# A change to a kernel

A Trainium2 kernel in raw Bass. Each change is traced through the code before it is run; then its result is given, and at the end why.

## The inputs

From the reference program:

~~~python
D_MODEL = 1024
BATCH = 1
SEQ = 256
DEPTH = 2
M_HEADS = 4
M_QK_DIM = 128
M_V_DIM = 256
M_QK_WIDTH = M_HEADS * M_QK_DIM
M_V_WIDTH = M_HEADS * M_V_DIM
M_CHUNK = 64
CONV_K = 4
A_Q_HEADS = 16
A_KV_HEADS = 4
A_HEAD_DIM = 64
A_GROUP = A_Q_HEADS // A_KV_HEADS
A_Q_WIDTH = A_Q_HEADS * A_HEAD_DIM
A_KV_WIDTH = A_KV_HEADS * A_HEAD_DIM
WINDOW = 128
N_BUCKETS = 32
MAX_DISTANCE = 128
D_FF = 4 * D_MODEL
EPS = 1e-6
IN_SIZES = (2 * M_QK_WIDTH, M_V_WIDTH, M_V_WIDTH, M_HEADS, M_HEADS,
            A_Q_WIDTH, A_KV_WIDTH, A_KV_WIDTH, D_MODEL, D_MODEL)
N_IN = sum(IN_SIZES)
DEPTH_2 = 1
HEAD_DIM = 64
N_HEADS_MOBA = 8
N_HEADS_SB = 8
W_MOBA = N_HEADS_MOBA * HEAD_DIM
W_SB = N_HEADS_SB * HEAD_DIM
MOBA_BLOCK = 256
MOBA_TOPK = 3
Q_CHUNK = 128
PEER_HEADS = 8
PEER_NKEYS = 128
PEER_N_EXPERTS = PEER_NKEYS * PEER_NKEYS
PEER_QDIM = 256
PEER_HALF = PEER_QDIM // 2
PEER_TOPK = 16
PEER_TOK_CHUNK = 128
RMS_EPS = 1e-6
IN_WIDTH = sum(IN_SPLITS)
_drawn_inputs = setup_inputs
def setup_inputs(seed=0):
    out = dict(first_inputs(seed))
    for name, value in second_inputs(seed + 1).items():
        if name != "x":
            out[name + "_2"] = value
    return out
def setup_inputs(seed=0):
    import zlib
    import numpy as np
    out = dict(_drawn_inputs(seed))
    spreads = {}
    factors = {'conv_b': 3.53,
     'b_igate': 64.0,
     'attn_sinks': 3.911,
     'norm1_g_2': 3.935,
     'norm2_g_2': 17.102,
     'final_norm_g_2': 27.971}
    for name, (base, spread) in spreads.items():
        noise = np.random.default_rng([zlib.crc32(name.encode()), seed]).standard_normal(out[name].shape)
        drawn = base * np.exp(spread * noise) if base else spread * noise
        out[name] = __import__('jax').numpy.asarray(drawn.astype(out[name].dtype))
    for name, factor in factors.items():
        out[name] = (out[name] * factor).astype(out[name].dtype)
    return out
~~~

## The kernel

This version passes the check below. Parts that the changes do not touch are left out, as marked.

~~~python
from contextlib import ExitStack, contextmanager
import numpy as np
import concourse.bass as bass
from concourse import mybir
F32 = mybir.dt.float32
F32R = mybir.dt.float32r
U32 = mybir.dt.uint32
I32 = mybir.dt.int32
ALU = mybir.AluOpType
ACT = mybir.ActivationFunctionType
X = mybir.AxisListType.X
P = 128
D, SEQ, DEPTH = 1024, 256, 2
TT = SEQ // P
KT = D // P
# ... lines 16 to 19 left out
A_HEADS, A_KV, A_DH = 16, 4, 64
# ... lines 21 to 26 left out
H2, DH2 = 8, 64
W2 = H2 * DH2
P_HEADS, P_KEYS, P_TOP = 8, 128, 16
HP = 2 * P_HEADS
SLOTS = P_HEADS * P_TOP
# ... lines 32 to 40 left out
def route_after(g):
    first = {1: 3, 2: 11}.get(g, P_TOP * (g - 2) + 4)
# ... lines 43 to 50 left out
SIGNALS = {
# ... lines 52 to 70 left out
    "ak_part": "keys of a head are in place", "scores_done": "queries times keys", "mx_ready": "with their bias, and the largest",
    "negm_ready": "minus the maximum", "sink_diff": "the sink's exponent", "sink_exp": "its exp",
    "probs_ready": "exp of the logits, with sums", "denom": "the sum with the sink", "rinv_ready": "one over it",
    "probs_turned": "the weights are transposed, in PSUM", "pT_ready": "and in memory", "pv_done": "times the values",
    "ha_ready": "a tile of the output",
    "g_sig": "a branch's gate", "y_ready": "the sum of the branches", "y_hi": "its rounded part", "y_lo": "and the rest",
    "ff_turned": "the first of the MLP's middle, transposed, in PSUM", "ff_sq": "squares of the MLP's middle", "ff_hi": "their rounded part",
    "ff_lo": "and the rest", "mlp_added": "a part of the MLP is on the residual stream",
    "g_loaded": "a norm's weights are here", "x_fin": "the first block's output",
# ... lines 80 to 86 stand in the diff
    "query_in": "and in memory", "query_done": "half of a tile's first queries", "half_sum": "TensorE is through with the first half of the last sum",
    "x_scaled": "a half of the last tile times the norm's weights", "ms_sum": "the last tile's mean square with eps",
    "half_ready": "the first half of the last tile of the result", "other_half_ready": "the other half",
    "keys_loaded": "sub-keys are here", "keys_turned": "transposed, in PSUM", "keys_ready": "and in memory",
    "iota": "0 .. 15", "rank_done": "scores of a head's sub-keys", "rank_ready": "in memory",
    "top8": "the best eight", "top8_at": "where they are", "top8_out": "the scores without them", "next8": "the next eight",
    "next8_at": "where they are", "top_f": "places as floats", "cand": "sums of the best of both halves",
    "pos_i": "places in both halves", "pos_f": "as floats", "pick": "one-hot", "picked": "times the sub-keys' numbers",
    "both_f": "the sub-keys' numbers", "expert_f": "the experts' numbers", "expert_ready": "as indices",
# ... lines 96 to 135 left out
    for name, i, _ in layer_units():
        if name in f_in:
            out.append(f_unit(of["w_in"][l], f_in[name] + 256 * i))
        elif name in t_in:
# ... lines 140 to 142 left out
        elif name in f_of:
# ... lines 144 to 154 left out
    for name, i, _ in second_units():
        if name in f_in:
            out.append(f_unit(w, f_in[name] + 256 * i))
        elif name in t_in:
# ... lines 159 to 199 left out
    def mark(self, name, key=0, by=1):
        assert (name, self.scope, key) not in self.where, (name, key)
        self.total[name] = self.total.get(name, 0) + by
        self.where[name, self.scope, key] = self.total[name]
        return by
    def at(self, name, key=0, scope=None):
        return self.known.where[name, self.scope if scope is None else scope, key] if self.known else 1
# ... lines 207 to 213 left out
def build(nc, A, out, known):
    counts = Counts(known)
    ctx = ExitStack()
    at, mark = counts.at, counts.mark
    S = {name: ctx.enter_context(nc.semaphore(name)) for name in SIGNALS}
    with ctx:
# ... lines 220 to 225 left out
        xb_hi, xb_lo = sb("xb_hi", [P, KT, SEQ], F32R), sb("xb_lo", [P, KT, SEQ], F32R)
# ... lines 227 to 268 left out
        mo = view("mo", o, TT * D).rearrange("p (t d) -> p t d", t=TT)
# ... lines 270 to 284 left out
        att = [ctx.enter_context(nc.psum_tensor(f"att{b}", [P, 512], F32)) for b in range(4)]
# ... lines 286 to 300 left out
            return arena[:, used[name][0] + at:used[name][0] + at + size]
        moba_bias = area("bias", 0, H2 * 384).rearrange("p (h c) -> p h c", h=H2)
        g_row = area("bias", H2 * 384, D)
        g_mlp, g_next = area("mo", 0, D), area("mo", D, D)
# ... lines 305 to 311 stand in the diff
        stay, stop, left = (area("ak", i * 768, 768).rearrange("p (h c) -> p h c", h=2) for i in range(3))
        raw_keys = mo.rearrange("p t d -> p (t d)").rearrange("p (h n) -> p h n", h=HP)
        keys = aq.rearrange("p k t -> p (k t)").rearrange("p (h n) -> p h n", h=HP)
        queries = area("ga", 0, HP * SEQ).rearrange("p (h t) -> p h t", h=HP)
# ... lines 316 to 345 left out
        def unit_dma(sp, u):
            g = counts.unit(u)
            src = A["units2"][u * P:(u + 1) * P, :] if counts.scope == "second" else A["units"][counts.scope, u * P:(u + 1) * P, :]
            if USER[g] is not None:
                sp.wait_ge(S["lo_ready"], USER[g] + 1)
            sp.dma_start(raw[SLOT[g]], src).then_inc(S[f"w_loaded{SLOT[g]}"], mark(f"w_loaded{SLOT[g]}", u, 16))
        def sync_program(sp):
# ... lines 353 to 358 left out
            for l in range(DEPTH):
                counts.scope = l
                for u, unit in enumerate(units):
# ... lines 362 to 369 left out
                    elif unit == ("wo", 0, "T"):
                        sp.wait_ge(S["turned"], at("turned", ("hm", KT - 1)))
# ... lines 372 to 380 left out
            for u, unit in enumerate(units2):
# ... lines 382 to 384 left out
                elif unit == ("mix", 0, "T"):
                    sp.wait_ge(S["x_lo"], at("x_lo", ("y2", KT - 1)))
# ... lines 387 to 390 left out
            sp.wait_ge(S["pair_done"], at("pair_done", STEPS[-1]))
# ... lines 392 to 398 left out
        def split_hi(act, u):
# ... lines 400 to 404 left out
            nc.scalar.copy(w_hi[:, s, :], raw[s]).then_inc(S["hi_ready"], 1)
        def split_lo(dve, u):
            s = SLOT[counts.unit(u)]
            dve.wait_ge(S["hi_ready"], counts.unit(u) + 1)
            nc.vector.tensor_tensor(w_lo[:, s, :], raw[s], w_hi[:, s, :].bitcast(F32), ALU.subtract).then_inc(S["lo_ready"], 1)
        def passes(out_, lh, ll, rh, rl, first, last):
# ... lines 411 to 419 stand in the diff
                    m = passes(banks[0][:, n_ * SEQ:(n_ + 1) * SEQ], h[:, k, n_ * P:(n_ + 1) * P],
                               lw[:, k, n_ * P:(n_ + 1) * P], xh[:, k, :], xl[:, k, :], k == 0, k == 7)
            m.then_inc(S["unit_done"], mark("unit_done", key))
        def unit_y(banks, s, xh, xl, key, turned=None):
            h, lw = whi(s, "F"), wlo(s, "F")
            for b in range(2):
                for n_ in range(2):
# ... lines 427 to 433 stand in the diff
        def unit_v(banks, s, xh, xl, key):
            h, lw = whi(s, "F"), wlo(s, "F")
            for t in range(TT):
                for k in range(8):
                    tok = slice(t * P, (t + 1) * P)
                    m = passes(banks[0][:, t * 256:(t + 1) * 256], xh[:, k, tok], xl[:, k, tok],
                               h[:, k, :], lw[:, k, :], k == 0, k == 7)
            m.then_inc(S["unit_done"], mark("unit_done", key))
        def half_t(banks, s, xh, xl, t, k0, first, last, ks=range(4)):
            h, lw = whi(s, "T"), wlo(s, "T")
            tok = slice(t * P, (t + 1) * P)
# ... lines 445 to 448 left out
        def by_tile(pe, operands, ua, k0, first, last, tag, between=lambda t: None, normed=None):
            for t in range(TT):
                for n_, u in enumerate((ua, ua + 1)):
                    b, s, xh, xl = operands(u, t == 0)
                    if normed:
                        pe.wait_ge(S["x_lo"], at("x_lo", (normed, t, n_)))
                    half_t(b, s, xh, xl, t, k0[n_], first[n_], last[n_], range(3))
                    if n_ == 1:
                        between(t)
                    m = half_t(b, s, xh, xl, t, k0[n_], first[n_], last[n_], range(3, 4))
                    if t == 0:
# ... lines 460 to 467 stand in the diff
        eps_d, eps_v, idle, zero_all, idle_dve = small[:, 240:242], small[:, 242:250], small[:, 251:252], small[:, 252:253], small[:, 253:254]
        junk = hn
        def norm_act(act, tag, t):
            if tag == "mix" and counts.scope == 0:
                act.wait_ge(S["x_loaded"], at("x_loaded", t, "start"))
            elif tag in ("mix", "fin"):
                before = counts.scope - 1 if tag == "mix" else DEPTH - 1
                act.wait_ge(S["mlp_added"], at("mlp_added", (1, t), before))
# ... lines 476 to 490 left out
        def norm_dve(dve, tag, t, g):
            dve.wait_ge(S["rstd_ready"], at("rstd_ready", (tag, t)))
            nc.vector.scalar_tensor_tensor(hn[:, t, :], x_res[:, t, :], rstd[:, t:t + 1], g, ALU.mult, ALU.mult).then_inc(
                S["hn_ready"], mark("hn_ready", (tag, t)))
        def tile_pe(pe, tag, t):
            pe.wait_ge(S["hn_ready"], at("hn_ready", (tag, t)))
            for k in range(KT):
                m = nc.tensor.transpose(att[2 * t + k // 4][:, (k % 4) * P:(k % 4 + 1) * P], hn[:, t, k * P:(k + 1) * P], ident[:])
                if k % 4 == 3:
                    m.then_inc(S["turned"], mark("turned", (tag, t, k // 4)))
        def tile_act(act, dst_hi, tag, t):
            for b in range(2):
                act.wait_ge(S["turned"], at("turned", (tag, t, b)))
                nc.scalar.copy(dst_hi[:, 4 * b:4 * b + 4, t * P:(t + 1) * P], att[2 * t + b][:].rearrange("p (k n) -> p k n", k=4)).then_inc(
                    S["x_hi"], mark("x_hi", (tag, t, b)))
        def tile_dve(dve, dst_hi, dst_lo, tag, t, halves=range(2)):
            for b in halves:
                dve.wait_ge(S["x_hi"], at("x_hi", (tag, t, b)))
                nc.vector.tensor_tensor(dst_lo[:, 4 * b:4 * b + 4, t * P:(t + 1) * P], att[2 * t + b][:].rearrange("p (k n) -> p k n", k=4),
                                        dst_hi[:, 4 * b:4 * b + 4, t * P:(t + 1) * P].bitcast(F32), ALU.subtract).then_inc(
                    S["x_lo"], mark("x_lo", (tag, t, b)))
        def turn_pe(pe, src, tag, ready, kts=KT):
            for t in range(TT):
                pe.wait_ge(S[ready[t][0]], at(*ready[t]))
                for k in range(kts):
                    m = nc.tensor.transpose(att[k // 2][:, (k % 2) * SEQ + t * P:(k % 2) * SEQ + (t + 1) * P],
                                            src(k, t), ident[:])
                    if t == TT - 1:
                        m.then_inc(S["turned"], mark("turned", (tag, k)))
        def turn_act(act, dst_hi, tag, scale, kts=KT):
            for k in range(kts):
                act.wait_ge(S["turned"], at("turned", (tag, k | 1)))
                ps = att[k // 2][:, (k % 2) * SEQ:(k % 2 + 1) * SEQ]
                nc.scalar.activation(dst_hi[:, k, :], ps, ACT.Copy, scale=scale(k)).then_inc(S["x_hi"], mark("x_hi", (tag, k)))
        def turn_dve(dve, dst_hi, dst_lo, tag, scale, kts=KT):
            for k in range(kts):
                dve.wait_ge(S["x_hi"], at("x_hi", (tag, k | 1)))
                ps = att[k // 2][:, (k % 2) * SEQ:(k % 2 + 1) * SEQ]
                nc.vector.scalar_tensor_tensor(dst_lo[:, k, :], ps, scale(k), dst_hi[:, k, :].bitcast(F32),
                                                   ALU.mult, ALU.subtract).then_inc(S["x_lo"], mark("x_lo", (tag, k)))
# ... lines 531 to 535 left out
        mx, negm, sums, esink, rinv = (small[:, 60 + 8 * i:68 + 8 * i] for i in range(5))
# ... lines 537 to 563 left out
        def layer_pe(pe, l):
            def step(u, first_time=True):
# ... lines 566 to 574 left out
                xh, xl = (xb_hi, xb_lo) if name in ("bm", "wo", "down") else (xa_hi, xa_lo)
# ... lines 576 to 622 left out
            def scores(j):
                if j == 0:
                    pe.wait_ge(S["num_ready"], at("num_ready", (3, 1)))
                    emptied(pe, "ak", 0)
                    emptied(pe, "aq", 3)
                else:
                    pe.wait_ge(S["pT_ready"], at("pT_ready", (j - 1, 2)))
                for g in range(GROUP):
                    h = GROUP * j + g
                    q, k_ = aq[:, h // 2, :], ak[:, h % 2, j, :]
                    nc.tensor.matmul(att[0][:, g * P:(g + 1) * P], q[:, 0:P], k_[:, 0:P], start=True, stop=True)
                    m = nc.tensor.matmul(att[1 + g // 2][:, (g % 2) * SEQ:(g % 2 + 1) * SEQ], q[:, P:2 * P], k_[:, :],
                                         start=True, stop=True)
                m.then_inc(S["scores_done"], mark("scores_done", j))
# ... lines 637 to 642 left out
            def pv(j):
# ... lines 644 to 648 left out
                v0, v1 = av[:, 0, j * A_DH:(j + 1) * A_DH], av[:, 1, j * A_DH:(j + 1) * A_DH]
# ... lines 650 to 659 left out
            def turn_ha():
                pe.wait_ge(S["x_lo"], at("x_lo", ("hm", KT - 1)))
# ... lines 662 to 664 left out
                    tile_pe(pe, "mix", 0)
            if l == 0:
                tile_pe(pe, "mix", 0)
            for u, (name, i, kind) in enumerate(units):
# ... lines 669 to 672 left out
                            lambda t: tile_pe(pe, "mix", 1) if t == 0 else None, "mix")
# ... lines 674 to 680 left out
                else:
                    b, s, xh, xl = step(u)
# ... lines 683 to 734 left out
        def layer_act(act, l):
# ... lines 736 to 778 left out
            def probs_take(j):
                if j >= 1:
                    act.wait_ge(S["pv_done"], at("pv_done", j - 1))
                for c in range(3):
                    act.wait_ge(S["probs_turned"], at("probs_turned", (j, c)))
                    nc.scalar.copy(pT[:, c, :, :], att[c][:].rearrange("p (h k) -> p h k", h=GROUP)).then_inc(
                        S["pT_ready"], mark("pT_ready", (j, c)))
# ... lines 786 to 788 left out
            def take(name, i):
# ... lines 790 to 810 left out
                elif name == "up":
                    k0 = 4 * (i // 2 % 2) + 2 * (i % 2)
# ... lines 813 to 826 left out
            tile_act(act, xa_hi, "mix", 0)
            split_hi(act, 2)
            norm_act(act, "mix", 1)
            tile_act(act, xa_hi, "mix", 1)
# ... lines 831 to 900 left out
        def layer_dve(dve, l):
# ... lines 902 to 984 left out
            def logits(j):
# ... lines 986 to 993 left out
                for t in range(TT):
                    for g in range(GROUP):
                        h = GROUP * j + g
                        if t == 0:
                            dst, b, src = lg[:, g, 0:P], bias[:, h, P:2 * P], att[0][:, g * P:(g + 1) * P]
                        else:
                            dst, b = lg[:, g, P:3 * P], bias[:, h, :]
                            src = att[1 + g // 2][:, (g % 2) * SEQ:(g % 2 + 1) * SEQ]
# ... lines 1002 to 1024 left out
            def take(name, i):
# ... lines 1026 to 1043 left out
                elif name in ("bm", "ba"):
# ... lines 1045 to 1050 left out
                    if name == "ba":
# ... lines 1052 to 1055 left out
                        nc.vector.tensor_tensor(xb_lo[:, 2 * i:2 * i + 2, :], y, xb_hi[:, 2 * i:2 * i + 2, :].bitcast(F32),
                                                    ALU.subtract).then_inc(S["y_lo"], mark("y_lo", i))
# ... lines 1058 to 1061 left out
                elif name == "up":
                    k0 = 4 * (i // 2 % 2) + 2 * (i % 2)
# ... lines 1064 to 1075 left out
            def ff_rest(i):
                k0 = 4 * (i // 2 % 2) + 2 * (i % 2)
                dve.wait_ge(S["ff_hi"], at("ff_hi", i))
                nc.vector.tensor_tensor(xb_lo[:, k0:k0 + 2, :], sq[:, 2 + i % 2, :].rearrange("p (n t) -> p n t", n=2),
                                            xb_hi[:, k0:k0 + 2, :].bitcast(F32), ALU.subtract).then_inc(
# ... lines 1081 to 1095 left out
            tile_dve(dve, xa_hi, xa_lo, "mix", 0)
# ... lines 1097 to 1100 left out
            tile_dve(dve, xa_hi, xa_lo, "mix", 1)
# ... lines 1102 to 1170 left out
        def layer_pool(pool, l):
# ... lines 1172 to 1175 left out
            for k in range(4):
                pool.wait_ge(S["silu_sig"], at("silu_sig", k))
                for kk in (2 * k, 2 * k + 1):
                    nc.gpsimd.tensor_tensor(qk[:, kk, :], qk[:, kk, :], sig[:, kk, :], ALU.mult).then_inc(
# ... lines 1180 to 1190 left out
            nc.gpsimd.tensor_tensor(n_ms, n_rec, n_rec, ALU.mult).then_inc(S["num_norm"], mark("num_norm", 0))
            pool.wait_ge(S["num_norm"], at("num_norm", 0))
            nc.gpsimd.tensor_tensor(n_ms, n_ms, n_ss, ALU.mult).then_inc(S["num_norm"], mark("num_norm", 1))
# ... lines 1194 to 1199 left out
        def start_pool(pool):
# ... lines 1201 to 1214 left out
            nc.gpsimd.tensor_scalar(neg_sink, neg_sink, -1.0, None, ALU.mult).then_inc(
# ... lines 1216 to 1239 left out
        for i in range(4):
            BEFORE2["gb2", i] = [("ga2", i)]
# ... lines 1242 to 1244 left out
        BY_DVE2 = {"yab", "mix"}
        def emptied2(eng, name, i):
            eng.wait_ge(S["emptied_dve" if name in BY_DVE2 else "emptied_act"], at("emptied_dve" if name in BY_DVE2 else "emptied_act", (name, i)))
        PAIRS = H2 // 2
# ... lines 1249 to 1259 stand in the diff
                if first_time:
                    pe.wait_ge(S["lo_ready"], counts.unit(u) + 1)
                    for p in BEFORE2.get((name, i), []):
                        emptied2(pe, *p)
                    if (name, i) in (("mix", 0), ("mix", 1)):
                        pe.wait_ge(S["y_lo"], at("y_lo", 2 * i + 1))
                xh, xl = (xb_hi, xb_lo) if name in ("yab", "pq") else (xa_hi, xa_lo)
                return BANKS[name, i], SLOT[counts.unit(u)], xh, xl
            def scores(tag, p):
                q, k_ = (qa, ka) if tag == "m" else (qb, kb)
                emptied2(pe, "ka" if tag == "m" else "kb", p // 2)
                for e in range(2):
                    rows = slice(64 * e, 64 * e + 64)
                    nc.tensor.matmul(att[e][:, 0:P], q[rows, p, 0:P], k_[rows, p, 0:P], start=True, stop=True)
# ... lines 1274 to 1303 stand in the diff
                    for i in range(4):
                        m = nc.tensor.transpose(att[b][:, i * P:(i + 1) * P], raw_keys[:, 4 * b + i, :], ident[:])
                    m.then_inc(S["keys_turned"], mark("keys_turned", b))
            def queries_of(t, n_, ks):
                s = SLOT[QUERY0]
                h, lw, tok = whi(s, "F"), wlo(s, "F"), slice(t * P, (t + 1) * P)
                for k in ks:
                    if n_ == 0 and k % 4 == 0:
                        pe.wait_ge(S["x_lo"], at("x_lo", ("n2", t, k // 4)))
# ... lines 1313 to 1347 left out
            def other_queries(h):
                b, s, xh, xl = operands(at_unit2["pq", h])
                unit_f(b, s, xh, xl, ("u", at_unit2["pq", h]))
            def row_times_coefficient(n):
                t = n // SLOTS
                first, last = n % SLOTS == 0, n % SLOTS == SLOTS - 1
                if first and t == 0:
                    emptied2(pe, "mix", 3)
                elif first:
# ... lines 1357 to 1359 left out
                m = nc.tensor.matmul(row_sums[t][0][:], diag[n % 4], rows_ring[PLACE[n]][:, D:D + 512], start=first, stop=last)
                if n == ITEMS - 1:
                    m.then_inc(S["half_sum"], mark("half_sum"))
                nc.tensor.matmul(row_sums[t][1][:], diag[n % 4], rows_ring[PLACE[n]][:, D + 512:ROW], start=first,
# ... lines 1364 to 1369 stand in the diff
                    by_tile(pe, operands, u, (0, 4), (True, False), (False, True), "va",
                            lambda t: tile_pe(pe, "n1", 1) if t == 0 else None, "n1")
                elif (name, i) == ("mix", 2):
                    pe.wait_ge(S["keys_ready"], at("keys_ready", 3))
                    by_tile(pe, operands, u, (0, 4), (True, False), (False, True), "mix",
# ... lines 1375 to 1397 stand in the diff
            rank_keys(0, [1])
            rank_keys(1)
            for n in range(ITEMS):
                for h, before in QUERIES_BEFORE.items():
                    if n == before:
                        other_queries(h)
                    elif n == before + 2:
                        rank_keys(h)
                row_times_coefficient(n)
        def second_act(act):
            def unit(name, i):
                act.wait_ge(S["unit_done"], at("unit_done", ("u", at_unit2[name, i])))
            def weights(tag, p):
                if tag == "m":
                    act.wait_ge(S["pair_negm"], at("pair_negm", p))
                    for e in range(2):
                        for t in range(TT):
                            piece = lg2[:, e, 0:P] if t == 0 else lg2[:, e, P:3 * P]
                            last = (e, t) == (1, 1)
                            nc.scalar.activation(piece, piece, ACT.Exp, bias=negm2[:, 2 * t + e:2 * t + e + 1],
                                                     accum_out=sums2[:, 2 * t + e:2 * t + e + 1]).then_inc(
                                S["pair_probs" if last else "pair_part"], mark("pair_probs" if last else "pair_part", (tag, p) if last else (p, e, t)))
                else:
                    act.wait_ge(S["pair_scores"], at("pair_scores", (tag, p)))
                    if p >= 1:
                        act.wait_ge(S["pair_probs"], at("pair_probs", (tag, p - 1)))
                    for e in range(2):
                        nc.scalar.activation(stay[:, e, :], att[e][:, 0:384], ACT.Sigmoid, scale=-1.0).then_inc(
                            S["odds"], mark("odds", (p, e, 0)))
                        nc.scalar.activation(stop[:, e, :], att[e][:, 0:384], ACT.Sigmoid).then_inc(
                            S["odds"], mark("odds", (p, e, 1)))
            def probs_take(tag, p):
                n_ = STEPS.index((tag, p))
                if n_ >= 1:
                    act.wait_ge(S["pair_done"], at("pair_done", STEPS[n_ - 1]))
                for e in range(2):
# ... lines 1434 to 1439 stand in the diff
                    nc.scalar.copy(keys[:, 4 * b:4 * b + 4, :], att[b][:].rearrange("p (h n) -> p h n", h=4)).then_inc(
                        S["keys_ready"], mark("keys_ready", b))
            def first_take(i):
                act.wait_ge(S["query_done"], at("query_done", (0, i)))
                nc.scalar.copy(queries[:, i, 0:P], acc[i][:, i * SEQ:i * SEQ + P]).then_inc(S["query_in"], mark("query_in", i))
            def first_rank(i):
                act.wait_ge(S["rank_done"], at("rank_done", (0, 0, i)))
                nc.scalar.copy(rank[0][:, i, :], att[i][:, i * P:(i + 1) * P]).then_inc(S["rank_ready"], mark("rank_ready", (0, 0, i)))
# ... lines 1448 to 1470 left out
            def take(name, i):
                b = BANKS[name, i]
                two = b[0][:].rearrange("p (n t) -> p n t", n=2)
                if name in ("qa", "qb"):
                    unit(name, i)
                    q = qa if name == "qa" else qb
                    nc.scalar.mul(q[:, 2 * i:2 * i + 2, :], two, DH2 ** -0.5).then_inc(
                        S["emptied_act"], mark("emptied_act", (name, i)))
                elif name in ("ka", "kb"):
                    unit(name, i)
                    k_ = ka if name == "ka" else kb
                    nc.scalar.copy(k_[:, 2 * i:2 * i + 2, :], two).then_inc(S["emptied_act"], mark("emptied_act", (name, i)))
                elif name in ("va", "vb") and i == 1:
                    unit(name, i)
                    v = va if name == "va" else vb
                    for t in range(TT):
                        nc.scalar.copy(v[:, t, :], b[t][:]).then_inc(S["emptied_act"], mark("emptied_act", (name, t)))
# ... lines 1488 to 1492 left out
                elif name == "yab":
                    act.wait_ge(S["y_ready"], at("y_ready", i))
                    nc.scalar.copy(xa_hi[:, 2 * i:2 * i + 2, :], ga[:, 2 * i:2 * i + 2, :]).then_inc(S["y_hi"], mark("y_hi", i))
                elif (name, i) == ("pq", 0):
                    unit(name, i)
                    nc.scalar.copy(queries[:, 0:2, P:2 * P], two[:, :, P:2 * P]).then_inc(
                        S["emptied_act"], mark("emptied_act", (name, i)))
                elif name == "pq":
                    unit(name, i)
                    nc.scalar.copy(queries[:, 2 * i:2 * i + 2, :], two).then_inc(
# ... lines 1503 to 1507 left out
            norm_act(act, "fin", 1)
            tile_act(act, xa_hi, "n1", 0)
            norm_act(act, "n1", 1)
# ... lines 1511 to 1527 stand in the diff
                    split_hi(act, at_unit2["pq", 1])
                    tile_act(act, xb_hi, "n2", 0)
                    norm_act(act, "n2", 1)
            first_take(0)
            first_rank(0)
            tile_act(act, xb_hi, "n2", 1)
# ... lines 1534 to 1560 left out
            act.wait_ge(S["rstd_ready"], at("rstd_ready", ("last", 1)))
# ... lines 1562 to 1566 left out
        def second_dve(dve):
            def unit(name, i):
                dve.wait_ge(S["unit_done"], at("unit_done", ("u", at_unit2[name, i])))
            def logits(p):
# ... lines 1571 to 1581 left out
                nc.vector.tensor_scalar(negm2, mx2, -1.0, None, ALU.mult).then_inc(S["pair_negm"], mark("pair_negm", p))
            def sticks(p):
                dve.wait_ge(S["odds_masked"], at("odds_masked", (p, 3)))
                for e in range(2):
                    for c0, c1 in ((0, P), (P, 3 * P)):
                        nc.vector.tensor_tensor_scan(left[:, e, c0:c1 - 1][:, ::-1], stay[:, e, c0 + 1:c1][:, ::-1],
                                                         zero_all[:, 0:1].broadcast_to([P, c1 - c0 - 1]), 1.0, ALU.mult, ALU.add).then_inc(
                            S["left_ready"], mark("left_ready", (p, e, c0)))
                dve.wait_ge(S["left_ready"], at("left_ready", (p, 1, P)))
                dve.wait_ge(S["pair_turned"], at("pair_turned", ("m", PAIRS - 1, 1) if p == 0 else ("s", p - 1, 1)))
                nc.vector.tensor_tensor(lg2[:, :, :], stop[:, :, :], left[:, :, :], ALU.mult).then_inc(
                    S["pair_probs"], mark("pair_probs", ("s", p)))
            def weights(tag, p):
                if tag == "m":
# ... lines 1596 to 1617 stand in the diff
                    unit(name, i)
                    for n_, g in enumerate((ga, gb)):
                        piece = g[:, 2 * i:2 * i + 2, :]
                        if n_ == 0:
                            dve.wait_ge(S["emptied_act"], at("emptied_act", ("gb2", 3)))
                        nc.vector.tensor_tensor(piece, b[n_][:].rearrange("p (n t) -> p n t", n=2), piece, ALU.mult).then_inc(
                            S["emptied_dve" if n_ == 1 else "y_part"], mark("emptied_dve" if n_ == 1 else "y_part", (name, i)))
# ... lines 1625 to 1628 left out
                    nc.vector.tensor_tensor(xa_lo[:, 2 * i:2 * i + 2, :], y, xa_hi[:, 2 * i:2 * i + 2, :].bitcast(F32),
                                                ALU.subtract).then_inc(S["y_lo"], mark("y_lo", i))
# ... lines 1631 to 1636 left out
                nc.vector.tensor_tensor(piece, BANKS["mix", 2 * half][t][:], piece, ALU.add).then_inc(
                    S["emptied_dve"], mark("emptied_dve", ("mix", 2 * half + t)))
            def top_first(t, h, lists):
                for values, val, idx, key in lists:
                    nc.vector.max(val[:, 0:8], values).then_inc(S["top8"], mark("top8", (t, h, key)))
                for values, val, idx, key in lists:
                    dve.wait_ge(S["top8"], at("top8", (t, h, key)))
                    nc.vector.max_index(idx[:, 0:8], val[:, 0:8], values).then_inc(S["top8_at"], mark("top8_at", (t, h, key)))
                for values, val, idx, key in lists:
                    dve.wait_ge(S["top8_at"], at("top8_at", (t, h, key)))
                    nc.vector.match_replace(values, val[:, 0:8], values, LOWEST).then_inc(
                        S["top8_out"], mark("top8_out", (t, h, key)))
            def top_next(t, h, lists):
                for values, val, idx, key in lists:
                    dve.wait_ge(S["top8_out"], at("top8_out", (t, h, key)))
                    nc.vector.max(val[:, 8:16], values).then_inc(S["next8"], mark("next8", (t, h, key)))
                for values, val, idx, key in lists:
                    dve.wait_ge(S["next8"], at("next8", (t, h, key)))
                    nc.vector.max_index(idx[:, 8:16], val[:, 8:16], values).then_inc(
                        S["next8_at"], mark("next8_at", (t, h, key)))
            def route(g, part):
                t, h = g // P_HEADS, g % P_HEADS
                halves = [(rank[t][:, 2 * h + i, :], top_s[:, i, :], top_i[:, i, :], i) for i in range(2)]
                sums = [(cand.rearrange("p a b -> p (a b)"), best[:, g, :], pos, 2)]
# ... lines 1661 to 1668 left out
                elif part == 1:
# ... lines 1670 to 1672 left out
                    nc.vector.tensor_tensor(cand, top_s[:, 0, :].unsqueeze(2).broadcast_to([P, P_TOP, P_TOP]),
                                            top_s[:, 1, :].unsqueeze(1).broadcast_to([P, P_TOP, P_TOP]), ALU.add).then_inc(
# ... lines 1675 to 1679 left out
                else:
# ... lines 1681 to 1688 left out
                    for i in range(2):
                        nc.vector.tensor_tensor(pick[:, i], pos_f[:, i, :].unsqueeze(2).broadcast_to([P, P_TOP, P_TOP]),
                                                iota16.unsqueeze(1).broadcast_to([P, P_TOP, P_TOP]), ALU.is_equal).then_inc(
                            S["pick"], mark("pick", (t, h, i)))
                    dve.wait_ge(S["pick"], at("pick", (t, h, 1)))
                    for i in range(2):
                        nc.vector.tensor_tensor(pick[:, i], pick[:, i], top_f[:, i, :].unsqueeze(1).broadcast_to([P, P_TOP, P_TOP]),
                                                ALU.mult).then_inc(S["picked"], mark("picked", (t, h, i)))
# ... lines 1697 to 1699 left out
                    nc.vector.scalar_tensor_tensor(expert_f, both_f[:, 0, :], float(P_KEYS), both_f[:, 1, :], ALU.mult, ALU.add).then_inc(
# ... lines 1701 to 1706 left out
            def diff(g):
                nc.vector.tensor_scalar(weight[:, g * P_TOP:(g + 1) * P_TOP], best[:, g, :], best[:, g, 0:1], None,
                                        ALU.subtract).then_inc(S["best_diff"], mark("best_diff", g))
            def head_weights(g):
                dve.wait_ge(S["best_exp"], at("best_exp", g))
                nc.vector.reciprocal(wsum[:, g:g + 1], wsum[:, g:g + 1]).then_inc(S["wrec"], mark("wrec", g))
                dve.wait_ge(S["wrec"], at("wrec", g))
                w = weight[:, g * P_TOP:(g + 1) * P_TOP]
                nc.vector.tensor_scalar(w, w, wsum[:, g:g + 1], None, ALU.mult).then_inc(S["weighted"], 1)
# ... lines 1716 to 1726 left out
            def last_norm():
                dve.wait_ge(S["g_last_loaded"], at("g_last_loaded"))
                dve.wait_ge(S["rstd_ready"], at("rstd_ready", ("last", 0)))
                nc.vector.scalar_tensor_tensor(x_res[:, 0, :], x_res[:, 0, :], rstd[:, 0:1], g_last, ALU.mult, ALU.mult).then_inc(
                    S["final_ready"], mark("final_ready"))
            def last_tile():
# ... lines 1733 to 1740 left out
                for n_ in range(2):
                    half = slice(512 * n_, 512 * n_ + 512)
                    dve.wait_ge(S["x_peer"], at("x_peer", (1, n_)))
                    nc.vector.tensor_tensor(junk[:, 0, half], x_res[:, 1, half], g_last[:, half], ALU.mult).then_inc(
# ... lines 1745 to 1748 left out
                dve.wait_ge(S["rstd_ready"], at("rstd_ready", ("last", 1)))
                dve.wait_ge(S["x_scaled"], at("x_scaled", 0))
                nc.vector.tensor_scalar(x_res[:, 1, 0:512], junk[:, 0, 0:512], rstd[:, 1:2], None, ALU.mult).then_inc(
# ... lines 1752 to 1763 left out
            def x_fin(t):
                dve.wait_ge(S["g_loaded"], at("g_loaded", "fin", DEPTH - 1))
                dve.wait_ge(S["rstd_ready"], at("rstd_ready", ("fin", t)))
                nc.vector.scalar_tensor_tensor(x_res[:, t, :], x_res[:, t, :], rstd[:, t:t + 1], g_row, ALU.mult, ALU.mult).then_inc(
# ... lines 1768 to 1776 left out
            norm_dve(dve, "n1", 0, g_next)
            tile_dve(dve, xa_hi, xa_lo, "n1", 0)
            x_fin(1)
            norm_dve(dve, "n1", 1, g_next)
# ... lines 1781 to 1798 stand in the diff
            split_lo(dve, at_unit2["pq", 1])
            head_weights(0)
            for n in range(ITEMS):
                row_dot(n)
                if n < 2:
                    split_lo(dve, at_unit2["pq", 2 + n])
                for h, before in QUERIES_BEFORE.items():
                    if n == before + 5 and h + 2 < P_HEADS:
# ... lines 1807 to 1816 left out
        def second_pool(pool):
# ... lines 1818 to 1821 left out
            for t in range(TT):
                dst = dist_i[:, 0:P] if t == 0 else dist_i[:, P:3 * P]
                nc.gpsimd.iota(dst, pattern=[[1, P * (t + 1)]], base=-P * t, channel_multiplier=-1).then_inc(
# ... lines 1825 to 1828 left out
            for h in range(H2):
                nc.gpsimd.tensor_scalar(moba_bias[:, h, :], dist, 2.0 ** (-8.0 * (h + 1) / H2), None, ALU.mult).then_inc(
# ... lines 1831 to 1839 left out
            for p in range(PAIRS):
                pool.wait_ge(S["left_one"], at("left_one", 3 * P - 1))
                pool.wait_ge(S["odds"], at("odds", (p, 1, 1)))
# ... lines 1843 to 1876 left out
        def _(sp):
            sync_program(sp)
        @block.gpsimd
        def _(pool):
# ... lines 1881 to 1887 left out
        def _(act):
# ... lines 1889 to 1895 left out
        def _(dve):
# ... lines 1897 to 1903 left out
        def _(pe):
# ... lines 1905 to 1912 left out
def kernel(**inputs):
# ... lines 1914 to 1923 left out
    for _ in range(2):
        nc = bacc.Bacc("TRN2", target_bir_lowering=False, num_devices=1)
        A = {n[3:]: nc.dram_tensor(n, a.shape, F32, kind="ExternalInput").ap() for n, a in arrays.items()}
# ... lines 1927 to 1930 left out
~~~

## The check

Each version is built for the chip and then run in the instruction-level simulator with its race detector on. The run must end, and the outputs must be finite and agree with the reference within bounds. A version can fail by a data race, a semaphore race, a deadlock, NaN or inf, wrong values, a read of memory that it has not written, or a refusal by the build. The simulator fills memory that was never written with NaN and refuses most reads of bytes that still belong to an earlier tile. The race detector takes semaphore waits and drains, with what follows from them, as order. Queue order serves between TensorE's matmuls and transposes, except in the row-tile case below; on another engine it does not order a compute instruction's write after an earlier compute instruction's read, whatever the distance. It also counts as data races, when nothing orders them, two engines on one PSUM bank and 32-partition quadrant, reads included; two matmuls from different row tiles of one tiling mode into one bank and quadrant; and two Pool instructions in which different Q7 cores both read or both write the same 16 partitions, the cores being counted from each operand's start partition. A wait on an engine's compute instruction covers its earlier compute instructions. Most reads of SBUF or PSUM bytes last written under another tensor's name are refused, padding included.

## Change 1, to the kernel above

~~~diff
--- before.py
+++ after.py
@@ -80,7 +80,7 @@
     "dist": "a step of the distances", "alibi": "a head's slope times distance", "moba_bias": "without the future",
     "left_one": "nothing is broken off in front of the last key", "pair_scores": "queries times keys",
     "pair_mx": "with their bias, and the largest", "pair_negm": "minus the maximum", "pair_part": "an exp",
-    "pair_probs": "all weights of a pair", "pair_rinv": "one over their sums", "odds": "the odds to stop at a key or pass it",
+    "pair_probs": "all weights of a pair", "pair_rinv": "one over their sums", "pair_scaled": "the weights times that", "odds": "the odds to stop at a key or pass it",
     "odds_masked": "without the future", "left_ready": "what is left of the stick", "pair_turned": "weights transposed, in PSUM",
     "pair_pT": "and in memory", "pair_done": "times the values", "y_part": "the first of two steps into memory",
     "y_ready2": "a pair's output is in memory",
@@ -305,7 +305,6 @@
         qa, ka = aq[:, 0:4, :], aq[:, 4:8, :]
         qb, kb = qk[:, 0:4, :], qk[:, 4:8, :]
         va, vb = (area("mv", i * TT * W2, TT * W2).rearrange("p (t v) -> p t v", t=TT) for i in range(2))
-        ya, yb = (mo[:, i, :].rearrange("p (t v) -> p t v", t=TT) for i in range(2))
         lg2 = area("mqk", 0, 768).rearrange("p (h c) -> p h c", h=2)
         pT2 = area("mqk", 768, 768).rearrange("p (h c k) -> p h c k", h=2, c=3)
         dist_i, dist = area("mqk", 768, 384).bitcast(I32), area("mqk", 1536, 384)
@@ -411,9 +410,11 @@
             nc.tensor.matmul(out_, lh, rh, start=first, stop=False)
             nc.tensor.matmul(out_, ll, rh, start=False, stop=False)
             return nc.tensor.matmul(out_, lh, rl, start=False, stop=last)
-        def unit_f(banks, s, xh, xl, key, turned=None):
+        def unit_f(banks, s, xh, xl, key, turned=None, between=lambda: None):
             h, lw = whi(s, "F"), wlo(s, "F")
             for n_ in range(2):
+                if n_ == 1:
+                    between()
                 for k in range(8):
                     if turned and n_ == 0:
                         nc.tensor.wait_ge(S["x_lo"], at("x_lo", (turned, k | 1)))
@@ -427,7 +428,7 @@
                     for k in range(4):
                         kk = 4 * b + k
                         if turned and n_ == 0:
-                            nc.tensor.wait_ge(S["x_lo"], at("x_lo", (turned, kk | 1)))
+                            nc.tensor.wait_ge(S["x_lo"], at("x_lo", (turned, kk)))
                         m = passes(banks[b][:, n_ * SEQ:(n_ + 1) * SEQ], h[:, kk, n_ * P:(n_ + 1) * P],
                                    lw[:, kk, n_ * P:(n_ + 1) * P], xh[:, kk, :], xl[:, kk, :], k == 0, k == 3)
             m.then_inc(S["unit_done"], mark("unit_done", key))
@@ -460,8 +461,10 @@
                         m.then_inc(S["tile_done"], mark("tile_done", (tag, n_)))
                     else:
                         m.then_inc(S["unit_done"], mark("unit_done", ("u", u)))
-        def unit_t(banks, s, xh, xl, k0, first, last, key):
+        def unit_t(banks, s, xh, xl, k0, first, last, key, between=lambda: None):
             for t in range(TT):
+                if t == 1:
+                    between()
                 m = half_t(banks, s, xh, xl, t, k0, first, last)
             m.then_inc(S["unit_done"], mark("unit_done", key))
         ssq, rstd = small[:, 0:2], small[:, 2:4]
@@ -1249,11 +1252,9 @@
         FIRST_ATT = 3
         STEPS = [(tag, p) for tag in "ms" for p in range(PAIRS)]
         mx2, negm2, sums2, rinv2 = (small[:, 100 + 4 * i:104 + 4 * i] for i in range(4))
-        def pair_at(u):
+        def scored_at(u):
             n_, odd = divmod(u - FIRST_ATT, 2)
-            if not 0 <= n_ < len(STEPS):
-                return False, None, None
-            return odd == 0, STEPS[n_], STEPS[n_ - 1] if n_ else None
+            return STEPS[n_] if odd == 0 and 0 <= n_ < len(STEPS) else None
         def second_pe(pe):
             def operands(u, first_time=True):
                 name, i, kind = units2[u]
@@ -1274,30 +1275,29 @@
                     m = nc.tensor.matmul(att[e][:, P:3 * P], q[rows, p, P:2 * P], k_[rows, p, :], start=True, stop=True)
                 m.then_inc(S["pair_scores"], mark("pair_scores", (tag, p)))
             def turned(tag, p):
-                pe.wait_ge(S["pair_probs"], at("pair_probs", (tag, p)))
-                if (tag, p) != STEPS[0]:
-                    pe.wait_ge(S["y_ready2"], at("y_ready2", STEPS[STEPS.index((tag, p)) - 1]))
+                if tag == "m":
+                    pe.wait_ge(S["pair_scaled"], at("pair_scaled", (p, 1)))
+                else:
+                    pe.wait_ge(S["pair_probs"], at("pair_probs", (tag, p)))
                 for e in range(2):
                     for c in range(3):
                         m = nc.tensor.transpose(att[2 + e][:, c * P:(c + 1) * P], lg2[:, e, c * P:(c + 1) * P], ident[:])
                     m.then_inc(S["pair_turned"], mark("pair_turned", (tag, p, e)))
             def product(tag, p):
                 v = va if tag == "m" else vb
+                n_ = STEPS.index((tag, p))
                 emptied2(pe, "va" if tag == "m" else "vb", 1)
                 pe.wait_ge(S["pair_pT"], at("pair_pT", (tag, p, 1)))
+                if n_ >= 1:
+                    pe.wait_ge(S["x_lo"], at("x_lo", ("y2", n_ - 1)))
                 for e in range(2):
                     h = 2 * p + e
                     v0, v1 = v[:, 0, h * DH2:(h + 1) * DH2], v[:, 1, h * DH2:(h + 1) * DH2]
-                    c0 = 3 * P + e * DH2
-                    nc.tensor.matmul(att[2][:, c0:c0 + DH2], pT2[:, e, 0, :], v0, start=True, stop=True)
-                    second = att[3][:, c0:c0 + DH2]
-                    nc.tensor.matmul(second, pT2[:, e, 1, :], v0, start=True, stop=False)
-                    m = nc.tensor.matmul(second, pT2[:, e, 2, :], v1, start=False, stop=True)
+                    first, second = (att[2 + t][DH2 * e:DH2 * e + DH2, 3 * P:4 * P] for t in range(TT))
+                    nc.tensor.matmul(first, v0, pT2[:, e, 0, :], start=True, stop=True)
+                    nc.tensor.matmul(second, v0, pT2[:, e, 1, :], start=True, stop=False)
+                    m = nc.tensor.matmul(second, v1, pT2[:, e, 2, :], start=False, stop=True)
                 m.then_inc(S["pair_done"], mark("pair_done", (tag, p)))
-            def turn_y():
-                pe.wait_ge(S["pair_pT"], at("pair_pT", ("s", PAIRS - 1, 1)))
-                ready = ("y_ready2", ("s", PAIRS - 1))
-                turn_pe(pe, lambda k, t: (ya if k < 4 else yb)[:, t, (k % 4) * P:(k % 4 + 1) * P], "y2", [ready, ready])
             def turn_keys():
                 pe.wait_ge(S["keys_loaded"], at("keys_loaded", HP - 1))
                 for b in range(4):
@@ -1364,6 +1364,7 @@
                                  stop=last).then_inc(S["rows_multiplied"], 1)
             tile_pe(pe, "n1", 0)
             for u, (name, i, kind) in enumerate(units2):
+                fresh, late = scored_at(u), scored_at(u - 2)
                 if (name, i) in (("va", 1), ("mix", 3)) or name == "pq":
                     continue
                 if (name, i) == ("va", 0):
@@ -1375,23 +1376,18 @@
                             lambda t: tile_pe(pe, "n2", 0) if t == 1 else None)
                 else:
                     b, s, xh, xl = operands(u)
+                    between = (lambda: turned(*late)) if late else (lambda: None)
                     if kind == "F":
-                        unit_f(b, s, xh, xl, ("u", u))
+                        unit_f(b, s, xh, xl, ("u", u), between=between)
                     elif kind == "Y":
                         unit_y(b, s, xh, xl, ("u", u), "y2" if i == 0 else None)
                     else:
-                        unit_t(b, s, xh, xl, 4 * (i % 2), i % 2 == 0, i % 2 == 1, ("u", u))
-                scored, pair, before = pair_at(u)
-                if pair and scored:
-                    if before:
-                        product(*before)
-                    scores(*pair)
-                elif pair:
-                    turned(*pair)
-                if (name, i) == ("gb2", 3):
-                    product(*STEPS[-1])
-                    turn_y()
-                elif (name, i) == ("mix", 0):
+                        unit_t(b, s, xh, xl, 4 * (i % 2), i % 2 == 0, i % 2 == 1, ("u", u), between)
+                if late:
+                    product(*late)
+                if fresh:
+                    scores(*fresh)
+                if (name, i) == ("mix", 0):
                     turn_keys()
             first_queries()
             other_queries(1)
@@ -1434,6 +1430,12 @@
                     act.wait_ge(S["pair_turned"], at("pair_turned", (tag, p, e)))
                     nc.scalar.copy(pT2[:, e, :, :], att[2 + e][:, 0:384].rearrange("p (c k) -> p c k", c=3)).then_inc(
                         S["pair_pT"], mark("pair_pT", (tag, p, e)))
+            def y_rounded(tag, p):
+                n_ = STEPS.index((tag, p))
+                act.wait_ge(S["pair_done"], at("pair_done", (tag, p)))
+                for t in range(TT):
+                    nc.scalar.copy(xb_hi[:, n_, t * P:(t + 1) * P], att[2 + t][:, 3 * P:4 * P]).then_inc(
+                        S["x_hi"], mark("x_hi", ("y2", n_) if t == 1 else ("y2 first", n_)))
             def keys_take():
                 for b in range(4):
                     act.wait_ge(S["keys_turned"], at("keys_turned", b))
@@ -1511,17 +1513,17 @@
             tile_act(act, xa_hi, "n1", 1)
             split_hi(act, 2)
             for u, (name, i, kind) in enumerate(units2[:at_unit2["pq", 0]]):
+                fresh, late = scored_at(u), scored_at(u - 2)
                 if 0 < u and (name, i) != ("mix", 3):
                     split_hi(act, u + 2)
+                if late:
+                    probs_take(*late)
                 take(name, i)
-                scored, pair, _ = pair_at(u)
-                if pair and scored:
-                    weights(*pair)
-                elif pair:
-                    probs_take(*pair)
-                if (name, i) == ("gb2", 3):
-                    turn_act(act, xb_hi, "y2", lambda k: 1.0)
-                elif (name, i) == ("mix", 0):
+                if late:
+                    y_rounded(*late)
+                if fresh:
+                    weights(*fresh)
+                if (name, i) == ("mix", 0):
                     keys_take()
                 elif (name, i) == ("mix", 3):
                     norm_act(act, "n2", 0)
@@ -1596,22 +1598,21 @@
                     logits(p)
                 else:
                     sticks(p)
-            def y_take(tag, p):
-                y = ya if tag == "m" else yb
-                if tag == "m":
-                    dve.wait_ge(S["pair_probs"], at("pair_probs", (tag, p)))
-                    nc.vector.reciprocal(rinv2, sums2).then_inc(S["pair_rinv"], mark("pair_rinv", p))
-                    dve.wait_ge(S["pair_rinv"], at("pair_rinv", p))
-                dve.wait_ge(S["pair_done"], at("pair_done", (tag, p)))
+            def normalise(p):
+                dve.wait_ge(S["pair_probs"], at("pair_probs", ("m", p)))
+                nc.vector.reciprocal(rinv2, sums2).then_inc(S["pair_rinv"], mark("pair_rinv", p))
+                dve.wait_ge(S["pair_rinv"], at("pair_rinv", p))
+                for t, (c0, c1) in enumerate(((0, P), (P, 3 * P))):
+                    nc.vector.tensor_tensor(lg2[:, :, c0:c1], lg2[:, :, c0:c1],
+                                            rinv2[:, 2 * t:2 * t + 2].unsqueeze(2).broadcast_to([P, 2, c1 - c0]), ALU.mult).then_inc(
+                        S["pair_scaled"], mark("pair_scaled", (p, t)))
+            def y_rest(tag, p):
+                n_ = STEPS.index((tag, p))
+                dve.wait_ge(S["x_hi"], at("x_hi", ("y2", n_)))
                 for t in range(TT):
-                    dst = y[:, t, P * p:P * (p + 1)].rearrange("p (e d) -> p e d", e=2)
-                    src = att[2 + t][:, 3 * P:4 * P].rearrange("p (e d) -> p e d", e=2)
-                    if tag == "m":
-                        ins = nc.vector.tensor_tensor(dst, src, rinv2[:, 2 * t:2 * t + 2].unsqueeze(2).broadcast_to([P, 2, DH2]),
-                                                      ALU.mult)
-                    else:
-                        ins = nc.vector.tensor_copy(dst, src)
-                    ins.then_inc(S["y_part" if t == 0 else "y_ready2"], mark("y_part" if t == 0 else "y_ready2", (tag, p)))
+                    tok = slice(t * P, (t + 1) * P)
+                    nc.vector.tensor_tensor(xb_lo[:, n_, tok], att[2 + t][:, 3 * P:4 * P], xb_hi[:, n_, tok].bitcast(F32),
+                                            ALU.subtract).then_inc(S["x_lo"], mark("x_lo", ("y2", n_) if t == 1 else ("y2 first", n_)))
             def take(name, i):
                 b = BANKS[name, i]
                 if name == "yab":
@@ -1781,18 +1782,17 @@
             tile_dve(dve, xa_hi, xa_lo, "n1", 1)
             split_lo(dve, 2)
             for u, (name, i, kind) in enumerate(units2[:at_unit2["pq", 0]]):
+                fresh, late = scored_at(u), scored_at(u - 2)
+                if scored_at(u - 1) and scored_at(u - 1)[0] == "m":
+                    normalise(scored_at(u - 1)[1])
                 if 0 < u and (name, i) != ("mix", 3):
                     split_lo(dve, u + 2)
                 take(name, i)
-                scored, pair, before = pair_at(u)
-                if pair and scored:
-                    if before:
-                        y_take(*before)
-                    weights(*pair)
-                if (name, i) == ("gb2", 3):
-                    y_take(*STEPS[-1])
-                    turn_dve(dve, xb_hi, xb_lo, "y2", lambda k: 1.0)
-                elif (name, i) == ("mix", 3):
+                if fresh:
+                    weights(*fresh)
+                if late:
+                    y_rest(*late)
+                if (name, i) == ("mix", 3):
                     peer_norm()
             for part in range(4):
                 route(0, part)
~~~

### Trace

1. Hunks in order.
   - SIGNALS gains `pair_scaled`.
   - `ya, yb`, views of `mo`, are dropped.
   - `unit_f` and `unit_t` gain `between`, called at the halfway point.
   - `unit_y` waits on `(turned, kk)` rather than `kk | 1`.
   - `pair_at` becomes `scored_at`. Step n is scored at u = 3 + 2n and is "late" at u = 5 + 2n.
   - `turned` loses its wait on `y_ready2` and gets `pair_scaled` for "m". Its banks are att[2] and att[3], columns 0:384.
   - `product` writes the output transposed: att[2+t], partitions 64e..64e+63, columns 384:512. It gains a wait on `x_lo` ("y2", n-1). `turn_y` goes.
   - The PE loop runs `turned(late)` mid-unit, then `product(late)`, then `scores(fresh)`.
   - ACT gains `y_rounded` into xb_hi[:, n], and its loop is reordered.
   - DVE gains `normalise` on lg2 and `y_rest` into xb_lo[:, n], and its loop is reordered.

2. Loop indices. There are eight steps: n = 0..3 are "m", n = 4..7 are "s". They are scored at u = 3, 5, .., 17 and late at u = 5, 7, .., 19. At u = 5 the late step is 0 and the fresh one is 1. At u = 13 the late step is 4 and the fresh one is 5. At u = 19 the late step is 7 and none is fresh. `normalise(n)` runs on DVE at u = 4 + 2n, which is 4, 6, 8, 10.

3. New operands of `product`. `first` is att[2][64e:64e+64, 384:512], with lhsT `v0` [128, 64] and rhs `pT2[:, e, 0, :]` [128, 128]. That gives 64 output partitions starting at 0 or 64, and 128 columns inside one bank. Both heads use all 128 contraction rows, so they are column tiles rather than row tiles. `start=True` on e = 1 clears only quadrants 2 and 3, so the groups of the two heads do not disturb each other. The transposed values in columns 0:384 were already copied out, by the wait on `pair_pT` (tag, p, 1). The operands are legal.

4. Do the waits let every engine proceed at u = 5?
   - PE runs half a unit, and `turned(0)` waits `pair_scaled` (0, 1). DVE gives that at u = 4 after ACT's exps of u = 3.
   - ACT `probs_take(0)` needs `pair_turned`. PE `product(0)` then needs `pair_pT`, and `scores(1)` follows it.
   - ACT `y_rounded(0)` needs `pair_done`, which `product(0)` gives.
   - DVE `weights(1)` is fed by `scores(1)`, and `y_rest(0)` then needs `x_hi`.
   - At u = 7, `product(1)` needs `x_lo` ("y2", 0), which `y_rest(0)` gives at u = 5.
   The printed waits form no cycle.

5. Is lg2 safe between steps? `turned(0)` reads lg2 on PE before `scores(1)`, and the `pair_scores` increment on the later matmul covers those reads. The opening of `logits` is among the left-out lines. In `sticks`, `dve.wait_ge(S["pair_turned"], ... ("m", PAIRS - 1, 1) if p == 0 else ("s", p - 1, 1))` precedes the write of lg2. `normalise(p)` waits `pair_probs` ("m", p) before multiplying, and `pair_rinv` before reading rinv2. The visible part closes.

6. sums2: could ACT's exps of step n+1 overwrite it before the reciprocal of step n? ACT waits `pair_negm`, which DVE issues in `logits(n+1)` at u = 5 + 2n, after `normalise(n)` at u = 4 + 2n. A wait on a DVE instruction covers its earlier ones, so the read is done.

7. The removed wait in `turned`. It held the transposes into att[2] and att[3] until DVE had read the previous output out of those banks. The reader is now `y_rest(n-1)`: `nc.vector.tensor_tensor(xb_lo[:, n_, tok], att[2 + t][:, 3 * P:4 * P], ...)`. It touches columns 384:512 in all four quadrants. The transposes write columns 0:384 of the same banks on all partitions. The Trainium skill's PSUM page says a collision is per bank and quadrant, whatever the columns, and the hardware does not arbitrate it. So an order is still needed.

8. For "m", n = 1: `y_rest(0)` is on DVE at u = 5. `normalise(1)` is at u = 6, later on the same queue. `turned(1)` waits `pair_scaled` (1, 1), which covers `y_rest(0)`. ACT's `y_rounded(0)` is covered too, because `y_rest` waited `x_hi`. The same holds for n = 2 and n = 3.

9. For "s", n = 4: `turned` waits only `pe.wait_ge(S["pair_probs"], at("pair_probs", (tag, p)))`. The increment is the last instruction of `sticks(0)`, run by DVE at u = 11 under `if fresh: weights(*fresh)`. The next lines of that iteration are `if late: y_rest(*late)`, with late step 3. So `y_rest(3)` is issued after the instruction that satisfies the wait, and the wait says nothing about it.

10. Does another wait of PE cover `y_rest(3)` before `turned(4)` in the middle of unit 13?
    - `lo_ready`: unit 13 is split by `split_lo(dve, u + 2)` at DVE u = 11, ahead of `weights` and `y_rest` in the body. Unit 12 was split at u = 10. The first split after `y_rest(3)` is unit 14, which PE waits for only after unit 13.
    - `x_lo` ("y2", 3): PE waits for it in `product(4)`, after `turned(4)`.
    - BEFORE2 for these units: only yab and mix are emptied by DVE, so the others go through `emptied_act`. No printed ACT line by then waits on DVE work later than `sticks(0)`. ACT's "s" weights wait `pair_scores` and an earlier `pair_probs`.
    - Pool's `odds_masked` comes before `sticks`.
    No printed line orders the two accesses.

11. Could ACT collide as well? `y_rounded(3)` precedes ACT's `weights(4)` at u = 11. Its `odds` feed Pool, then `sticks(0)`, then `pair_probs`, so ACT's read is ordered. Only DVE's read is exposed. The same gap recurs for n = 5, 6, 7 at u = 15, 17, 19.

12. Remaining places.
    - `product(n)` waits `x_lo` ("y2", n-1), so its own writes to columns 384:512 come after both readers.
    - xb_hi and xb_lo are rewritten for n2 only after yab. Key columns 0..7 match the step index, the head layout puts head 2p+e at partitions 64e, and `unit_y` waits for each kk.
    - mo is no longer used for ya and yb. The key load still waits `x_lo` ("y2", KT - 1).
    - The rounding and subtraction read PSUM as one tensor input each, which is legal.

13. Weighing. The arithmetic and the progress of the waits hold up. The fault is a missing order between DVE's `y_rest(3)` reading att[2] and att[3] and TensorE's transposes of ("s", 0) writing the same banks and quadrants. It does not depend on timing, because the race detector needs a chain of waits and none is printed. The forecast is a data race on a PSUM bank, first at u = 13.

Verdict before the run: it fails with a data race (chance of passing: 8 in 100).

### Result

The version failed with a data race.

~~~text
PsumBankConflict: PSUM bank conflict (core 0): PE WRITE(att2) and the earlier DVE READ(att2) both use PSUM bank 6, partitions 0-31, and nothing orders them: the earlier instruction is DVE instruction #768 and engine PE is only synchronized with DVE instructions through #767.
Prior Instruction I-6214 : DVE TensorTensor wait:S[x_hi]>=60 out=[dt.float32r@xb_lo_set+768:[[2048, 128], [1, 128]]] in=[dt.float32@att2_set+384:[[512, 128], [1, 128]], dt.float32@xb_hi_set+768:[[2048, 128], [1, 128]]] op=AluOpType.subtract  update:S[x_lo]++1
Current Instruction I-14627 :  PE Matmult wait:S[pair_probs]>=5 out=[dt.float32@att2_set:[[512, 128], [1, 128]]] in=[dt.float32@ident_set:[[128, 128], [1, 128]], dt.float32@arena_set+14352:[[29224, 128], [1, 128]]] start_tensor_calc=True stop_tensor_calc=True is_transpose=True tile_size=(128, 128) tile_position=(0, 0) 
~~~

## Trying a fix

Step 9 found it: DVE #768, writing `xb_lo` at 768, is `y_rest(3)`; the PE transpose waiting `pair_probs` >= 5 is `turned("s", 0)`, covered only through #767, the end of `sticks(0)`. "s" transposes need `x_lo` of the previous step, also for the later steps that step 11 names.

~~~diff
--- before.py
+++ after.py
@@ -1280,4 +1280,5 @@
                 else:
                     pe.wait_ge(S["pair_probs"], at("pair_probs", (tag, p)))
+                    pe.wait_ge(S["x_lo"], at("x_lo", ("y2", STEPS.index((tag, p)) - 1)))
                 for e in range(2):
                     for c in range(3):
~~~

The wait covers both DVE reads of the previous output and, through `x_hi`, ScalarE's reads, for all four "s" steps. The "m" steps already have `pair_scaled`. `y_rest(3)` runs at u = 11 and needs only `product(3)`, which TensorE issued in that iteration, so no cycle arises. No count or space changes. The remaining risk is a second fault, hidden behind this one, in the reordered loops or their left-out lines. Chance of passing: 85 in 100.

The patched version passed the check.

The run confirms that the added `x_lo` wait removes the race on the simulator; the patched version was not run on a chip. The patch cures the fault. It gives up the overlap of "s" transposes with `y_rest`, which was the race; the second half of the unit, queued behind them on TensorE, now waits for `y_rest` as well.

The forecast's "needs only `product(3)`" is false: `y_rest(3)` also waits `x_hi` from `y_rounded(3)` and queues behind `sticks(0)`, which needs `odds_masked`. Its conclusion of no cycle stands.

## Why change 1 failed

Two engines collide per bank and quadrant, at disjoint columns too: the message and the Trainium skill's PSUM page both say so. There the hardware does not arbitrate: accesses that overlap in time raise an error notification, and colliding readers mostly get wrong data (this version was not run on a chip). Before the change, the `y_ready2` wait in `turned` held the transposes until DVE had taken the previous output.

The trace in hindsight. Steps 9 and 10 decided it, and both hold: the `pair_probs` wait is met before `y_rest(3)`, and no printed wait covers that read. Step 5 left the opening of `logits` open because it is not printed, and step 10 leaned on printed ACT lines with some of `take` left out; the message settles the latter for this pair of instructions. Step 11's recurrence at n = 5, 6, 7 was not reached by the failing run; the patched version's wait stands in the "s" branch and covers those steps as well.

To carry over. When a change removes or moves a wait that held a PSUM bank, see that some wait still orders the next access by another engine to the same bank and quadrant, read or write, at any column, after the last access that the old wait covered. Check on the queue that raises its signal whether the signal comes before or after that last access.
